# A change to a kernel

A Trainium2 kernel in raw Bass. Each change is traced through the code before it is run; then its result is given, and at the end why.

## The inputs

From the reference program:

~~~python
D_MODEL = 1024
BATCH = 1
SEQ = 128
DEPTH = 2
DEC_BATCH = 1
DEC_SEQ = 128
PAST_LEN = 128
GRID_W = 64
A_HEADS = 8
A_KV_HEADS = 2
A_HEAD_DIM = 64
A_WINDOW = 128
A_BLOCK = 128
ROPE_BASE = 10000.0
B_HEADS = 4
B_HEAD_DIM = 64
B_DECAY_RANK = 64
B_AAA_RANK = 64
B_GATE_RANK = 128
B_GN_EPS = 64e-5
C_HEADS = 4
C_KEY_DIM = 32
C_VAL_DIM = 64
C_GATE_RANK = 16
C_GATE_NORM = 16.0
C_CHUNK = 64
D_FF = 2816
N_EXPERTS = 8
TOP_K = 2
D_FF_EXPERT = 3584
LN_EPS = 1e-5
DN_ALPHA = (2.0 * DEPTH) ** 0.25
DN_BETA = (8.0 * DEPTH) ** -0.25
A_Q_W = A_HEADS * A_HEAD_DIM
A_KV_W = A_KV_HEADS * A_HEAD_DIM
B_W = B_HEADS * B_HEAD_DIM
C_K_W = C_HEADS * C_KEY_DIM
C_V_W = C_HEADS * C_VAL_DIM
IN_SPLITS = (A_Q_W, A_KV_W, A_KV_W, B_W, B_W, B_W, C_K_W, C_K_W, C_V_W, C_V_W, D_MODEL, D_MODEL, D_MODEL)
IN_W = sum(IN_SPLITS)
NEG_INF = -1e30
F32 = jnp.float32
kernel_name = "hybrid_prefix_swa_rwkv7_gla_diffusion_step"
~~~

The reference program's inputs, by name, type and shape:

~~~text
x_prompt: float32 [1, 128, 1024]
x_sample: float32 [1, 128, 1024]
cache_attn_k: float32 [1, 2, 128, 2, 64]
cache_attn_v: float32 [1, 2, 128, 2, 64]
state_rwkv: float32 [1, 2, 2, 4, 64, 64]
state_gla: float32 [1, 2, 2, 4, 32, 64]
c: float32 [1, 1024]
c_ctx: float32 [1024]
w_ada: float32 [2, 1024, 6144]
b_ada: float32 [2, 6144]
w_in: float32 [2, 1024, 5376]
attn_sink: float32 [2, 8]
rwkv_w0: float32 [2, 2, 256]
rwkv_w_a: float32 [2, 2, 1024, 64]
rwkv_w_b: float32 [2, 2, 64, 256]
rwkv_a0: float32 [2, 2, 256]
rwkv_a_a: float32 [2, 2, 1024, 64]
rwkv_a_b: float32 [2, 2, 64, 256]
rwkv_g_a: float32 [2, 1024, 128]
rwkv_g_b: float32 [2, 128, 256]
rwkv_k_k: float32 [2, 256]
rwkv_k_a: float32 [2, 256]
rwkv_r_k: float32 [2, 4, 64]
rwkv_ln_g: float32 [2, 256]
rwkv_ln_b: float32 [2, 256]
gla_gate_a: float32 [2, 2, 1024, 16]
gla_gate_b: float32 [2, 2, 16, 128]
gla_gate_bias: float32 [2, 2, 128]
gla_norm_g: float32 [2, 64]
w_up_a: float32 [2, 512, 1024]
w_up_b: float32 [2, 256, 1024]
w_up_c: float32 [2, 256, 1024]
w_out: float32 [2, 1024, 1024]
ln1_g: float32 [2, 1024]
ln1_b: float32 [2, 1024]
ln2_g: float32 [2, 1024]
ln2_b: float32 [2, 1024]
ffn_w_gate: float32 [1, 1024, 2816]
ffn_w_up: float32 [1, 1024, 2816]
ffn_w_down: float32 [1, 2816, 1024]
moe_router: float32 [1, 1024, 8]
moe_w_gate: float32 [1, 8, 1024, 3584]
moe_w_up: float32 [1, 8, 1024, 3584]
moe_w_down: float32 [1, 8, 3584, 1024]
~~~

## The kernel

This version passes the check below. Parts that the changes do not touch are left out, as marked.

~~~python
from contextlib import ExitStack
import numpy as np
import concourse.bass as bass
from concourse import mybir
ALU = mybir.AluOpType
ACT = mybir.ActivationFunctionType
AX = mybir.AxisListType
F32 = mybir.dt.float32
U32 = mybir.dt.uint32
I32 = mybir.dt.int32
P = 128
D = 1024
KC = D // P
TOK = 2 * P
L = 2
TW = 256
RING = 6
FF = 2816
FFE = 3584
NE = 8
DENSE_UNITS = FF // TW
EXPERT_UNITS = FFE // TW
# ... lines 23 to 37 left out
LN_EPS = 1e-5
# ... lines 39 to 41 left out
H = P // 2
HALVES = [slice(0, H), slice(H, P)]
# ... lines 44 to 47 left out
ADA_TILES = 6 * D // TW
ADA_FIRST = ADA_TILES // 3
EARLY = [f"ada{n}" for n in range(ADA_FIRST, ADA_TILES)]
# ... lines 51 to 57 stand in the diff
MIX_TILES = [len(m) for m in MIX]
MIX_BASE = [0, MIX_TILES[0], sum(MIX_TILES)]
CST = {}
MOE_TABLES = 664
def build_constants():
    t = np.arange(P)
    row, col = t[:, None], t[None, :]
    parts = []
    def add(name, a):
        CST[name] = (sum(x.shape[1] for x in parts), a.shape[1])
        parts.append(a.astype(np.float32))
# ... lines 69 to 76 left out
    first, second = row < 64, row >= 64
# ... lines 78 to 99 left out
    add("hm64", (t[:, None] // 64 == np.arange(2)[None]))
    add("hm32", (t[:, None] // 32 == np.arange(4)[None]))
    add("iota", np.broadcast_to(t, (P, P)))
    add("ln_eps", np.full((P, 1), LN_EPS))
# ... lines 104 to 109 stand in the diff
    ctx = ExitStack()
    with ctx:
        def sb(name, shape, dt=F32):
            return ctx.enter_context(nc.sbuf_tensor(name, shape, dt))
        used_names = {}
        def sem(name):
            if name not in used_names:
                used_names[name] = ctx.enter_context(nc.semaphore(name))
            return used_names[name]
# ... lines 119 to 126 left out
        hT = sb("hT", [P, KC, TOK])
# ... lines 128 to 140 left out
        glb = sb("glb", [32, 256])
        s0r = sb("s0r", [P, 4, 64])
        s0g = sb("s0g", [P, 2, 64])
        kcT = sb("kcT", [P, P])
        vc = sb("vc", [P, P])
        router = sb("router", [P, KC, NE])
# ... lines 147 to 153 stand in the diff
        passes_i = sb("passes_i", [P, OVER + 2], I32)
        fstate = sb("fstate", [P, 2, 2, P])
        gstate = rowbuf
        bank = [ctx.enter_context(nc.psum_tensor(f"bank{i}", [P, 512], F32)) for i in range(8)]
        def ada_rows(n):
            return bank[0][32 * (n % 4):32 * (n % 4) + 32, 0:TW]
        def C(name):
            a, n = CST[name]
            return cst[:, a:a + n]
        def shaped(v, shape):
            names = "abcdef"[:len(shape)]
            if len(shape) < 2:
                return v
            return v.rearrange(f"p ({' '.join(names)}) -> p {' '.join(names)}",
                               **{k: n for k, n in zip(names[:-1], shape[:-1])})
        def carver(area, size, start=0):
            at = [start]
            def cut(*shape):
                a, n = at[0], int(np.prod(shape))
                assert a + n <= size, (a, n, size)
                at[0] = a + n
                return shaped(area[:, a:a + n], shape)
            return cut
        def bk(i, *shape):
            return shaped(bank[i][:, 0:int(np.prod(shape))], shape)
        cut = carver(mixer, 8192)
# ... lines 180 to 186 left out
        cut = carver(wide, WIDE)
# ... lines 188 to 191 left out
        cut = carver(work, WORK)
# ... lines 193 to 196 left out
        cut = carver(wide, WIDE)
# ... lines 198 to 208 left out
        cut = carver(wide, WIDE, shared)
# ... lines 210 to 213 left out
        cut = carver(work, WORK)
# ... lines 215 to 218 left out
        oc, gsq = cut(512), cut(512)
        sg = carver(wide, WIDE)(2 * len(GATES) - 8, TOK)
# ... lines 221 to 230 stand in the diff
        late_sum += [wide[:, LATE_SLOTS * SLOT + 512 * t:LATE_SLOTS * SLOT + 512 * t + 512] for t in range(6)]
        late_sum += [work[:, 6400 + 512 * t:6912 + 512 * t] for t in range(4)]
        cut = carver(work, WORK)
        hid, sgt = [cut(2, TOK) for _ in range(2)], [cut(2, TOK) for _ in range(2)]
        moe_ring = area[:, 0:MOE_RING * SLOT].rearrange("p (s n) -> p s n", s=MOE_RING)
        accT = carver(area, RING * SLOT + WORK + WIDE, MOE_RING * SLOT)(KC, TOK)
        cut = carver(mixer, 8192)
        hN, xg, selT = cut(2, D), [cut(KC, P) for _ in range(4)], [cut(TOK) for _ in range(4)]
        sel, selg = [cut(2, P) for _ in range(2)], [cut(2, P) for _ in range(2)]
        cut = carver(hT[:, :, :].rearrange("p c n -> p (c n)"), KC * TOK)
        mhid, mhidT, msig = ([cut(TW) for _ in range(2)] for _ in range(3))
        cut = carver(cst, CST["spare"][0] + MOE_TABLES, CST["lv0T0"][0])
# ... lines 243 to 245 left out
        cut = carver(cst, CST["mask0"][0], CST["tri0"][0])
        lg, top8, idxf, gts, pick2, member, slotno = (cut(2, NE) for _ in range(7))
        gap, key, sorted_key, orderf, crowded = cut(2, 2), cut(NE), cut(NE), cut(NSP), cut(NSP)
        ranked, product, excess = cut(NE, NE), cut(2, NE, NE), cut(2, NSP)
        cut = carver(cst, CST["mask0"][0] + 4 * P, CST["mask0"][0] + P)
# ... lines 251 to 261 left out
        def slot2(s):
            return ring[:, s, :].rearrange("p (c n) -> p c n", c=2)
# ... lines 264 to 292 left out
            evac_at[name] = (EVAC[name], n[EVAC[name]])
        EV_ACT, EV_DVE = n["act"], n["dve"]
# ... lines 295 to 307 stand in the diff
            return len(PASSES[q]) == 1
        def unit_tiles(q, i, k):
# ... lines 310 to 329 left out
        def wait_used(eng, q, i, k):
            eng.wait_ge(sem("moe_used"), tile_at[unit_tiles(q, i, k)[-1]] + 1)
# ... lines 332 to 355 left out
        def over_passes(eng):
            eng.wait_ge(sem("passes_known"), 1)
            return eng.value_load(passes_i[0:1, 0:1], min_val=1, max_val=1 + OVER)
        @block.sync
        def _(sp):
# ... lines 361 to 382 left out
            def mixer_tiles(l):
                for i, name in enumerate(MIX[l]):
# ... lines 385 to 393 left out
                    else:
                        sp.wait_ge(sem("dense_gu_used" if s % 3 < 2 else "dense_d_used"),
                                   DENSE_UNITS if s < 3 else DENSE_UNITS - 1)
                    full = sem(f"full{s}")
                    if name in EARLY:
                        n = int(name[3:])
                        src = ins["ada"][n // ADA_TILES, n % ADA_TILES]
                    else:
                        src = weight_tile(l, name)
                    sp.dma_start(ring[:, s, :], src).then_inc(full, 16)
# ... lines 404 to 435 left out
            def moe_load(slot, expert, u, k, full):
                src = moe[:, k, bass.ds(expert * EXPERT_UNITS + u, 1)].rearrange("p u n -> p (u n)")
# ... lines 438 to 450 left out
                    sp.wait_ge(sem("ln_var"), 3)
# ... lines 452 to 488 left out
                            .then_inc(sem("kept"), 16)
# ... lines 490 to 492 left out
                                   gstate[32 * h:32 * h + 32, :, 64 * h:64 * h + 64]).then_inc(sem("kept"), 16)
                pool.wait_ge(sem("kept"), 160 * (l + 1))
        @block.tensor
        def _(pe):
# ... lines 497 to 517 left out
            def ada_turn(g):
# ... lines 519 to 522 left out
                cols = bank[1][:, c:c + 16].rearrange("p (k h s) -> p h k s", k=4, h=2)
# ... lines 524 to 527 left out
                last.then_inc(sem("ada_turned"), 1)
# ... lines 529 to 556 left out
                        pe.wait_ge(sem("mod_read"), 1)
                    if l == 0 and name == "gate0":
                        pe.wait_ge(sem("mod_read"), 2)
# ... lines 560 to 579 left out
            def attention_and_inputs(l):
                evacuated(pe, l, "kv")
                if l == 1:
                    pe.wait_ge(sem("mod_read"), 3)
# ... lines 584 to 600 left out
                for n in range(24):
                    src = pL[:, n // 2, P * (n % 2):P * (n % 2) + P] if n < 16 else pP[:, n - 16, :]
# ... lines 603 to 644 left out
            def rwkv_stream(l, st):
# ... lines 646 to 713 left out
                for d in range(2):
                    pe.wait_ge(sem(f"inv_T{d}"), k * LEVELS)
                    for c in range(2):
# ... lines 717 to 719 left out
                        for i in range(2):
                            h = 2 * c + i
                            for x in HALVES:
                                last = mm(bank[2 + d][x, 64 * h:64 * h + 64], AKQ[d][:, c, 0, i, x],
                                          Vn[:, st, 64 * h:64 * h + 64], start=(st == 0), stop=True,
                                          skip_group_check=True)
# ... lines 726 to 736 left out
                for d in range(2):
                    one, two = HALVES[d], HALVES[1 - d]
# ... lines 739 to 743 left out
                for d in range(2):
                    two = HALVES[1 - d]
# ... lines 746 to 751 left out
                for c in range(2):
                    out = bk(6, 2, P)[:, c, :]
                    if st == 1:
                        for d in range(2):
                            mm(out, s0c[:, 2 * d + c, :, :], KR[d][:, c, 1, :], start=(d == 0), stop=False,
                               skip_group_check=True)
# ... lines 758 to 784 left out
            def norm_and_gla(l):
# ... lines 786 to 808 left out
                for x in range(4):
                    for h in range(4):
                        rows = slice(32 * h, 32 * h + 32)
# ... lines 812 to 832 left out
                    last = mm(bk(4, 2, 256)[:, d, :], K2gn[:, d, :], cv[:, 0, :], start=True, stop=True)
                last.then_inc(sem("gs_done"), 1)
# ... lines 835 to 844 stand in the diff
                    if m in (1, 3, 5):
                        last.then_inc(sem("ln_f"), 1)
                return last
            def rows_outer(l, tiles, src, first_bank, ready=None):
                n = 0
                for name in tiles:
                    s, full = fills[(l, name)]
                    pe.wait_ge(sem(f"full{s}"), full)
                    if ready is not None:
                        pe.wait_ge(sem("merged_ready"), ready + n // 2 + 1)
                    if name == "out3":
                        last_rows(lambda m: bk(first_bank + m // 2, 2, TOK)[:, m % 2, :], slot2(s), src[:, n:n + 2, :]).then_inc(sem("tile_used"), 1)
# ... lines 857 to 864 left out
            def merge(l):
# ... lines 866 to 869 left out
                rows_outer(l, ["up_b"], obT, 4)
                pe.wait_ge(sem("up_read"), 2 * l + 1)
# ... lines 872 to 900 stand in the diff
                    acc(bk(2 * par, 2, TOK)[:, h, :], [(slot8(3 * par)[:, c, P * h:P * h + P], hT[:, c, :])
                                                       for c in range(KC)], h_from=h_from if h == 0 else None)
                    if between:
                        between()
                pe.wait_ge(sem(f"full{3 * par + 1}"), k * 16 + DENSE_FULL[3 * par + 1])
                for h in range(2):
                    last = acc(bk(2 * par + 1, 2, TOK)[:, h, :], [(slot8(3 * par + 1)[:, c, P * h:P * h + P], hT[:, c, :])
                                                                  for c in range(KC)])
# ... lines 909 to 946 stand in the diff
                k = DENSE_UNITS // 2
                gate_up(1, k)
                down(0, k, DENSE_UNITS - 2)
                pe.wait_ge(sem("dense_hid"), DENSE_UNITS - 2)
# ... lines 951 to 966 stand in the diff
                    if c % 2 == 0:
                        continue
                    for m in (c - 1, c):
                        for st in range(2):
                            last = nc.tensor.transpose(bk(4 + 2 * st + m // 4, 4, P)[:, m % 4, :],
                                                       hT[:, m, P * st:P * st + P], ident)
# ... lines 973 to 1042 left out
                def down_features(first_bank, par, tile, first, final):
                    for c in range(2):
                        for m in range(KC):
                            for half in range(2):
                                a = P * m + H * half
                                last = mm(bk(first_bank + m // 4, 4, P)[HALVES[half], m % 4, 0:LW],
                                          m2(tile)[:, c, a:a + H], mhid[par][:, P * c:P * c + LW],
                                          start=(first and c == 0 and m % 4 == 0), stop=(final and c == 1),
                                          skip_group_check=True)
# ... lines 1052 to 1088 left out
                def down(q, i):
                    u = unit_at[(q, i)]
                    if i == 0 and q >= 2:
                        pe.wait_ge(sem("moe_added"), added[(q - 2, "y")])
                    if is_wide(q):
                        pe.wait_ge(sem("moe_hid"), u + 1)
                    else:
                        pe.wait_ge(sem("moe_hidT"), narrow_at[(q, i)] + 1)
                    tiles = [wait_tile(t) for t in unit_tiles(q, i, 2)]
                    ends = i == 0, i == EXPERT_UNITS - 1
                    if q == BY_FEATURE:
                        down_features(YBANK[q], u % 2, tiles[0], *ends)
                    elif is_wide(q):
                        down_wide(YBANK[q], u % 2, tiles[0], *ends, places(q))
                    else:
                        down_narrow(YBANK[q], u % 2, tiles, *ends)
# ... lines 1105 to 1108 left out
                def between(m):
                    if m < 3:
                        if m == 0:
                            pe.wait_ge(sem("moe_sel"), 2)
                        for q, part, out in SOON[m]:
                            prepare_part(q, part, out)
                    if m == SUMMED:
                        pe.wait_ge(sem("moe_sums"), 1)
                        turn_sums(by_feature(ysb[YSB[BY_FEATURE]]), YBANK[BY_FEATURE]).then_inc(sem("moe_sums_turned"), 1)
                    for q, part in part_at(m):
                        pe.wait_ge(sem("moe_taken"), 3 * q + part)
                        if part == 0:
                            pe.wait_ge(sem("moe_added"), added_before(m))
                        prepare_part(q, part, 3)
                    for q, b in back_at(m):
                        pe.wait_ge(sem("moe_added"), added_before(m))
                        if b == 0:
                            pe.wait_ge(sem("moe_taken"), taken_before(m))
                        back(q, b, 3)
# ... lines 1128 to 1189 left out
        def _(act):
            af = nc.scalar.activation
            steps = [0]
            def chained(ins):
                steps[0] += 1
                ins.then_inc(sem("act_chain"), 1)
                act.wait_ge(sem("act_chain"), steps[0])
# ... lines 1197 to 1199 left out
            def ada_row(pair):
# ... lines 1201 to 1203 left out
                rows = slice(64 * (pair % 2), 64 * (pair % 2) + 64)
                af(rowbuf[rows, pair // 2 % 2, :], bank[0][rows, 0:TW], ACT.Copy).then_inc(sem("ada_row"), 1)
# ... lines 1206 to 1208 left out
            roots, sums = [0], [0]
            def square_root(buf):
                roots[0] += 1
                sums[0] += 1
                act.wait_ge(sem("root_in"), sums[0])
# ... lines 1214 to 1225 stand in the diff
                    for st in range(2):
                        cols = slice(P * st, P * st + P)
                        last = af(hT[:, m, cols], yLN[:, m, cols], ACT.Identity, bias=hgb[:, n, 1, m, st:st + 1],
# ... lines 1229 to 1232 left out
            def keep_x(n):
                l, half = n // 2, n % 2
                gb = lnp if n == 3 else lna
                for m in range(KC):
                    if m % 2 == 0:
                        act.wait_ge(sem("ln_normed"), 4 * n + m // 2 + 1)
# ... lines 1239 to 1244 left out
            def project(l, names):
                for name in names:
# ... lines 1247 to 1250 left out
                    done = sem("ev_act")
                    if name == "decay_rate":
                        af(tanhT, b[:, 0, :], ACT.Tanh)
                        af(aaT, b[:, 1, :], ACT.Copy).then_inc(done, 1)
                    elif name == "gate_gla":
                        af(sgaT[:], b[:, 0, :], ACT.Sigmoid)
                        af(glaT[:], b[0:32, 1, :], ACT.Copy).then_inc(done, 1)
                    elif name == "cog":
                        af(ogs[:], b, ACT.Sigmoid).then_inc(sem("sig_og"), 1)
                    elif name in GATES:
                        i = GATES.index(name)
                        af(gate_tile(l, i), b, ACT.Sigmoid).then_inc(done, 1)
                    else:
                        dst = {"bv": vT, "cv": cv}[name]
                        af(dst[:], b, ACT.Copy).then_inc(done, 1)
# ... lines 1266 to 1285 left out
            def rwkv(l):
# ... lines 1287 to 1290 left out
                for d in range(2):
                    for c in range(2):
                        af(aT[:, d, c, :], bk(4 + d, 2, TOK)[:, c, :], ACT.Sigmoid,
                           bias=rv[:, l, 2 * d + c:2 * d + c + 1])
                af(gT, bk(6, 2, TOK), ACT.Copy).then_inc(sem("rw_act"), 1)
                project(l, ["cv", "cog"])
                for st in range(2):
# ... lines 1298 to 1309 left out
                    for j in range(1, LEVELS + 1):
                        for d in range(2 if j > 1 else 0):
                            act.wait_ge(sem("inv_turned"), 2 * (LEVELS - 1) * (k - 1) + 2 * (j - 2) + d + 1)
                            af(TmT[d], bk(4 + 3 * d, 4, H), ACT.Copy).then_inc(sem("inv_TT"), 1)
                    for d in range(2):
                        act.wait_ge(sem("x_done"), 2 * (k - 1) + d + 1)
                        af(Xs[d], bank[2 + d][:, 0:256], ACT.Copy).then_inc(sem("xs_ready"), 1)
                    for d in range(2):
                        act.wait_ge(sem("u_done"), 2 * (k - 1) + d + 1)
                        af(nU[d], bank[4 + d][:, 0:256], ACT.Copy, scale=-1.0).then_inc(sem("nu_half"), 1)
                    if l == 0 and st == 1:
                        early_rows(1)
                    for d in range(2):
                        two = HALVES[1 - d]
                        act.wait_ge(sem(f"inv_TP{d}"), k * (LEVELS + 1))
                        af(nU[d][two], bank[4 + d][two, 0:256], ACT.Copy, scale=-1.0).then_inc(sem("nu_ready"), 1)
                    act.wait_ge(sem("y_done"), k)
                    af(yT[:, :, P * st:P * st + P], bk(6, 2, P), ACT.Copy).then_inc(sem("yT_ready"), 1)
                    if l == 0 and st == 0:
                        early_rows(1)
            def norm_and_gla(l):
                act.wait_ge(sem("gabs_ready"), l + 1)
                chained(af(glog, glog, ACT.Exp))
                af(glog, glog, ACT.Ln, bias=1.0).then_inc(sem("gln_ready"), 1)
# ... lines 1334 to 1342 left out
                square_root(gtm)
                project(l, gates[6:])
            def dense_sigmoid(e, r, u, par, first=False):
                act.wait_ge(sem("dense_gu_used"), u + 1)
# ... lines 1347 to 1352 stand in the diff
                    for st in range(2):
                        last = af(hN[:, st, 512 * half:512 * half + 512], bank[4 + 2 * st + half][:, :], ACT.Copy)
# ... lines 1355 to 1374 left out
                def between(m):
                    if m < 3:
                        for q, part, src in SOON[m]:
                            take_part(q, part, src)
                    for q, part in part_at(m):
                        take_part(q, part, 3)
                def static_passes():
                    sigmoid(*UNITS[0])
                    for m, (q, i) in enumerate(UNITS):
                        if not is_wide(q):
                            act.wait_ge(sem("moe_turned"), narrow_at[(q, i)] + 1)
                            af(mhidT[m % 2], bank[2][:, 0:TW], ACT.Copy).then_inc(sem("moe_hidT"), 1)
# ... lines 1387 to 1389 left out
                def looped_pass(j):
# ... lines 1391 to 1396 left out
                    af(selT[LOOP_XG], bank[3][:, 0:TOK], ACT.Copy).then_inc(sem("moe_loop_taken"), 1)
                    def sigmoid_of(i):
# ... lines 1399 to 1401 left out
                        af(msig[i % 2], bank[i % 2][:, 0:TW], ACT.Sigmoid).then_inc(sem("moe_loop_sig"), 1)
                    sigmoid_of(0)
                    for i in range(N):
                        act.wait_ge(sem("moe_loop_turned"), j * N + (i + 1))
                        af(mhidT[i % 2], bank[2][:, 0:TW], ACT.Copy).then_inc(sem("moe_loop_hidT"), 1)
# ... lines 1407 to 1411 left out
                with act.Fori(0, over_passes(act)) as j:
                    looped_pass(j)
            for l in range(L):
                attention(l)
                rwkv(l)
# ... lines 1417 to 1423 stand in the diff
        @block.vector
        def _(dve):
            v = nc.vector
            steps = [0]
            def chained(ins):
                steps[0] += 1
                ins.then_inc(sem("dve_chain"), 1)
                dve.wait_ge(sem("dve_chain"), steps[0])
            mul = lambda o, a, b: v.tensor_tensor(o, a, b, ALU.mult)
            add = lambda o, a, b: v.tensor_tensor(o, a, b, ALU.add)
            sub = lambda o, a, b: v.tensor_tensor(o, a, b, ALU.subtract)
# ... lines 1435 to 1437 left out
            def over(a, n, axis=1):
                x = a.unsqueeze(axis)
                shape = list(x.shape)
                shape[axis] = n
                return x.to_broadcast(shape)
            roots = [0]
            def finish_root(buf):
                roots[0] += 1
                dve.wait_ge(sem("root_out"), roots[0])
                chained(v.reciprocal(buf, buf))
            def inverse_root(buf, source, eps):
                v.tensor_scalar(buf, source, eps, None, ALU.add).then_inc(sem("root_in"), 1)
                finish_root(buf)
# ... lines 1451 to 1457 stand in the diff
            def take_modulations(l, c0, c1, source):
                chained(add(mod[:, l, c0:c1, :], shaped(source[:, 0:2 * (c1 - c0)], (c1 - c0, 2)),
                            over(bada[:, l, c0:c1], 2, 2)))
                for a in (8, 32):
                    if c0 <= a < c1:
# ... lines 1463 to 1469 stand in the diff
                        sh, sc = mod[:, 0, m, st:st + 1], mod[:, 0, 8 + m, st:st + 1]
                        last = scaled(hT[:, m, P * st:P * st + P], xT[:, m, P * st:P * st + P], sc, sh)
# ... lines 1472 to 1482 left out
            def project(l, names):
                for name in names:
# ... lines 1485 to 1490 left out
                    elif name == "kv":
                        if l > 0:
                            dve.wait_ge(sem("kept"), 160 * l)
# ... lines 1494 to 1505 left out
            def attention(l):
# ... lines 1507 to 1539 left out
                mul(pL, pL, over(den[:, 8:16], 256, 2)).then_inc(sem("probs_ready"), 1)
# ... lines 1541 to 1573 left out
            def rwkv_stream(l, st):
                k = 2 * l + st + 1
                cols = slice(P * st, P * st + P)
# ... lines 1577 to 1608 left out
                for j in range(1, LEVELS + 1):
                    n = (k - 1) * (LEVELS + 1) + j
                    for d in range(2):
                        dve.wait_ge(sem(f"inv_MT{d}"), n)
                        mul(Pm[d], bk(2 + 3 * d, 4, H), over(C(f"lv{j}"), 4)).then_inc(sem(f"inv_P{d}"), 1)
                    for d in range(2):
                        dve.wait_ge(sem(f"inv_TP{d}"), n)
                        T = Tm[d] if j < LEVELS else TmT[d]
                        sub(T, T, bk(3 + 3 * d, 4, H)).then_inc(sem(f"inv_T{d}"), 1)
# ... lines 1618 to 1625 left out
                for d in range(2):
                    two = HALVES[1 - d]
                    dve.wait_ge(sem(f"inv_MT{d}"), k * (LEVELS + 1))
                    v.tensor_copy(Ws[d][two], bk(6 + d, 4, H)[two]).then_inc(sem(f"inv_P{d}"), 1)
# ... lines 1630 to 1637 left out
            def norm_and_gla(l):
# ... lines 1639 to 1644 left out
                sub(glog, gtm, glog).then_inc(sem("gabs_ready"), 1)
                dve.wait_ge(sem("gn_sum"), 2 * l + 2)
                v.tensor_scalar(rtmp2, bk(3, 2, TOK), GN_EPS, None, ALU.add).then_inc(sem("root_in"), 1)
                dve.wait_ge(sem("gln_ready"), l + 1)
                sub(glog, gtm, glog).then_inc(sem("glog_ready"), 1)
# ... lines 1650 to 1658 left out
                for st in range(2):
                    for d in range(2):
                        x = 2 * st + d
                        cols = slice(P * st, P * st + P)
# ... lines 1663 to 1691 left out
            def merge(l):
                evacuated(dve, l, "gate11")
                for br, tile in enumerate(["up_a1", "up_b", "up_c"]):
# ... lines 1695 to 1697 left out
                    for b in range(4):
                        ps = bk((4 if br == 1 else 0) + b, 2, TOK)
                        last = mul((merged if br == 0 else mtmp)[:, 2 * b:2 * b + 2, :], ps, gate_tile(l, 4 * br + b))
                        if br == 2:
                            chained(last)
                            two = merged[:, 2 * b:2 * b + 2, :]
# ... lines 1704 to 1710 left out
            def layer_norm(n, last_norm=False):
# ... lines 1712 to 1716 left out
                for m in range(KC):
# ... lines 1718 to 1721 left out
                    elif m == 6 and not last_norm:
                        dve.wait_ge(sem("dense_d_used"), DENSE_UNITS)
                    for st in range(2):
                        cols = slice(P * st, P * st + P)
                        last = v.scalar_tensor_tensor(yLN[:, m, cols], f(m, cols),
                                                      mod[:, l, 24 * half + 16 + m, st:st + 1], xT[:, m, cols],
# ... lines 1728 to 1743 stand in the diff
                        cols = slice(P * st, P * st + P)
# ... lines 1745 to 1750 stand in the diff
                    dve.wait_ge(sem("dense_d_used"), u - 1)
                chained(mul(sgt[par], sgt[par], bk(2 * par, 2, TOK)))
                mul(hid[par], sgt[par], bk(2 * par + 1, 2, TOK)).then_inc(sem("dense_hid"), 1)
            def late_products(t):
                dve.wait_ge(sem(f"full{RING + t % LATE_SLOTS}"), 16 * (t // LATE_SLOTS + 1))
                w, total = late_w[t % LATE_SLOTS], shaped(late_sum[t], (2, TW))
# ... lines 1757 to 1759 left out
                            dve.wait_ge(sem("dve_chain"), steps[0] - 1)
# ... lines 1761 to 1766 left out
                            last.then_inc(sem("dve_chain"), 1)
# ... lines 1768 to 1770 left out
            def select_pass(q):
# ... lines 1772 to 1780 left out
                else:
# ... lines 1782 to 1785 left out
                    last = mul(halves[1], halves[0], gate.unsqueeze(3).to_broadcast([P, 2, 2, 64]))
                last.then_inc(sem("moe_sel"), 1)
            def by_rank(table, source):
                chained(mul(product, source.unsqueeze(2).to_broadcast([P, 2, NE, NE]),
                            ranked.unsqueeze(1).to_broadcast([P, 2, NE, NE])))
                chained(v.tensor_reduce(table, product, AX.X, ALU.add))
# ... lines 1792 to 1798 stand in the diff
                chained(last)
                for st in range(2):
                    last = v.max_index(idxu[:, st, :], top8[:, st, :], lg[:, st, :])
                sub(gap[:, 0, :], top8[:, :, 1], top8[:, :, 0]).then_inc(sem("gap_ready"), 1)
# ... lines 1803 to 1808 left out
                add(member, lg, pick2).then_inc(sem("member_ready"), 1)
# ... lines 1810 to 1863 left out
            def experts():
# ... lines 1865 to 1880 left out
                def add_part(q, b, src):
                    dve.wait_ge(sem("moe_back"), 4 * q + b + 1)
                    two = accT[:, 2 * b:2 * b + 2, :]
                    last = v.tensor_copy(two, bk(src, 2, TOK)) if q == 0 else add(two, two, bk(src, 2, TOK))
                    last.then_inc(sem("moe_added"), 1)
                def between(m):
                    if m == 2:
                        spilled()
                    for q in CHOSEN:
                        if CHOSEN[q] == m:
                            select_pass(q)
                    if m == SUMMED:
                        wait_used(dve, BY_FEATURE, EXPERT_UNITS - 1, 2)
                        take_sums(by_feature(ysb[YSB[BY_FEATURE]]), YBANK[BY_FEATURE]).then_inc(sem("moe_sums"), 1)
                    for q in TAKEN:
                        if TAKEN[q] == m:
                            if q == BY_FEATURE:
                                dve.wait_ge(sem("moe_sums_turned"), 1)
                            take_pass(q)
                    for q, b in back_at(m):
                        add_part(q, b, 3)
                def looped_pass(j):
# ... lines 1903 to 1909 left out
                    for i in range(N):
                        par = i % 2
                        dve.wait_ge(sem("moe_loop_sig"), j * N + (i + 1))
                        mul(msig[par], msig[par], bank[par][:, 0:TW]).then_inc(sem("moe_loop_step"), 1)
                        dve.wait_ge(sem("moe_loop_step"), j * (N + 1) + (i + 2))
                        mul(mhid[par], msig[par], bank[par][:, TW:2 * TW]).then_inc(sem("moe_loop_hid"), 1)
                    dve.wait_ge(sem("moe_used"), j * N_LOOP + (N_TILES + N_LOOP))
                    take_y(ysb[LOOP_YSB], LOOP_YBANK).then_inc(sem("moe_loop_added"), 1)
                    for b in range(4):
                        dve.wait_ge(sem("moe_loop_back"), j * 4 + (b + 1))
                        two = accT[:, 2 * b:2 * b + 2, :]
                        add(two, two, bk(BACK_BANKS[b], 2, TOK)).then_inc(sem("moe_loop_added"), 1)
# ... lines 1922 to 1931 left out
            for l in range(L):
# ... lines 1933 to 1936 left out
                rwkv_inputs(l)
                for st in range(2):
                    rwkv_stream(l, st)
# ... lines 1940 to 1946 stand in the diff
                merge(l)
                layer_norm(2 * l)
                if l == 0:
                    for t in LATE_START:
                        late_products(t)
                    for u in range(DENSE_UNITS):
                        dense_hidden(0, u, u, u % 2, u < 2)
                        for t in LATE_OF_UNIT[u]:
                            late_products(t)
                    dve.wait_ge(sem("ada_turned"), ADA_TILES // 4 + 1)
                    take_modulations(1, 0, 16, bank[3])
# ... lines 1958 to 1964 stand in the diff
                    route()
                    experts()
                    layer_norm(3, last_norm=True)
def lay_out(x):
# ... lines 1969 to 1979 left out
    rows = [chunks(x["rwkv_a0"]).reshape(P, L, 4)]
# ... lines 1981 to 2027 left out
    rows = row_tiles(np.concatenate([up_a, x["w_up_b"], x["w_up_c"], x["w_out"]], 1))
# ... lines 2029 to 2035 left out
def kernel(**inputs):
# ... lines 2037 to 2041 left out
    ins = {n: nc.dram_tensor(f"in_{n}", a.shape, mybir.dt.from_np(a.dtype), kind="ExternalInput").ap()
# ... lines 2043 to 2051 left out
~~~

## The check

Each version is built for the chip and then run in the instruction-level simulator with its race detector on. The run must end, and the outputs must be finite and agree with the reference within bounds. A version can fail by a data race, a semaphore race, a deadlock, NaN or inf, wrong values, a read of memory that it has not written, or a refusal by the build. The simulator fills memory that was never written with NaN and refuses most reads of bytes that still belong to an earlier tile. The race detector takes semaphore waits and drains, with what follows from them, as order. Queue order serves between TensorE's matmuls and transposes, except in the row-tile case below; on another engine it does not order a compute instruction's write after an earlier compute instruction's read, whatever the distance. It also counts as data races, when nothing orders them, two engines on one PSUM bank and 32-partition quadrant, reads included; two matmuls from different row tiles of one tiling mode into one bank and quadrant; and two Pool instructions in which different Q7 cores both read or both write the same 16 partitions, the cores being counted from each operand's start partition. A wait on an engine's compute instruction covers its earlier compute instructions. Most reads of SBUF or PSUM bytes last written under another tensor's name are refused, padding included.

## Change 1, to the kernel above

~~~diff
--- before.py
+++ after.py
@@ -51,7 +51,7 @@
 LATE_SLOTS = 3
 LATE_START = [0, 1]
 LATE_OF_UNIT = [[t for t in range(3 * u + 2, 3 * u + 5) if t < ADA_TILES] for u in range(DENSE_UNITS)]
-LATE_FIRST, LATE_MID = 8, 16
+LATE_GROUPS = ADA_TILES // 4
 MIX = [FIRST + EARLY * (l == 0) + GATES + ["up_a0", "up_a1", "up_b", "up_c"] + [f"out{i}" for i in range(4)]
        for l in range(L)]
 WEIGHTS = FIRST + GATES + ["up_a0", "up_a1", "up_b", "up_c"] + [f"out{i}" for i in range(4)]
@@ -104,6 +104,7 @@
     add("iota8", np.broadcast_to(np.arange(8), (P, 8)))
     add("order8", np.broadcast_to(np.arange(8) - 8.0 * NE * TOK * (np.arange(8) == FIXED), (P, 8)))
     add("sooner", np.broadcast_to((np.arange(NSP)[None, :] < np.arange(NSP)[:, None]).reshape(-1), (P, NSP * NSP)))
+    add("lead4", t[:, None] == 32 * np.arange(4)[None])
     return np.concatenate(parts, 1)
 NCST = build_constants().shape[1]
 def build_program(nc, ins, outs):
@@ -147,7 +148,7 @@
         kT = sb("kT", [P, TOK])
         av = sb("av", [P, 2, P])
         rowbuf = sb("rowbuf", [P, 2, TW])
-        zeros = sb("zeros", [P, 512])
+        picks = sb("picks", [P, 512])
         table_in = sb("table_in", [P, 1])
         idxu = sb("idxu", [P, 3, 8], U32)
         order_i = sb("order_i", [P, NE], I32)
@@ -221,10 +222,12 @@
         early_gates = [kfT[:, :, :], decay_rate[:, :, :], shaped(wbB[:, :], (2, TOK)), shaped(abB[:, :], (2, TOK))]
         def gate_tile(l, i):
             if l == 1 and i == 4:
-                return shaped(zeros[:, :], (2, TOK))
+                return shaped(picks[:, :], (2, TOK))
             return early_gates[i] if i < 4 else sg[:, 2 * i - 8:2 * i - 6, :]
         cut = carver(work, WORK)
-        merged, mtmp, yLN, rstd = cut(KC, TOK), cut(KC, TOK), cut(KC, TOK), cut(TOK)
+        merged, mtmp, yLN = cut(KC, TOK), cut(KC, TOK), cut(KC, TOK)
+        lnmean, lnvar, msq = cut(H), cut(H), cut(H)
+        MEAN_BANK = [5, 5, 0, 5]
         cut = carver(wide, WIDE)
         late_w = [cut(KC, TW) for _ in range(LATE_SLOTS)]
         late_sum = [mixer[:, 512 * t:512 * t + 512] for t in range(14)]
@@ -295,13 +298,6 @@
         def evacuated(eng, l, name):
             who, k = evac_at[name]
             eng.wait_ge(sem(f"ev_{who}"), (EV_ACT if who == "act" else EV_DVE) * l + k)
-        def dense_loop(eng, unit):
-            for par in range(2):
-                unit(0, par, par, par, True)
-            with eng.Fori(1, DENSE_UNITS // 2) as i:
-                for par in range(2):
-                    unit(0, i * 2 + par, i * 2 + par, par)
-            unit(0, DENSE_UNITS - 1, DENSE_UNITS - 1, 0)
         def places(q):
             return CAP[PASSES[q][0]] if len(PASSES[q]) == 1 else P
         def is_wide(q):
@@ -835,10 +831,8 @@
                 pe.wait_ge(sem("gsq_ready"), l + 1)
                 mm(bank[5][:, :], C("blkm"), gsq, start=True, stop=True).then_inc(sem("gms_done"), 1)
                 next_gates(6 if l == 0 else 1)
-            def last_rows(out, weights, x, between=None):
+            def last_rows(out, weights, x):
                 for m in range(KC):
-                    if between:
-                        between()
                     for c in range(2):
                         last = mm(out(m), weights[:, c, P * m:P * m + P], x[:, c, :],
                                   start=False, stop=(c == 1), skip_group_check=True)
@@ -872,29 +866,51 @@
                 rows_outer(l, ["up_c"], ocT, 0)
                 pe.wait_ge(sem("up_read"), 2 * l + 2)
                 rows_outer(l, [f"out{i}" for i in range(4)], merged, 4, ready=4 * l)
-            def late_rows(t0, t1):
-                for t in range(t0, t1):
+            def late_rows(g):
+                for t in range(4 * g, 4 * g + 4):
                     pe.wait_ge(sem("late_used"), t + 1)
-                    cols = bank[3 if t < LATE_FIRST else 2][:, 4 * t:4 * t + 4].rearrange("p (h s) -> p h s", h=2)
+                    rows, total = slice(32 * (t % 4), 32 * (t % 4) + 32), shaped(late_sum[t], (2, TW))
                     for st in range(2):
-                        for h in range(2):
-                            for x in range(2):
-                                a = 256 * st + P * h + H * x
-                                last = mm(cols[HALVES[x], h, st:st + 1], late_sum[t][:, a:a + H], C("ones")[:, 0:1],
-                                          start=True, stop=True)
-                    if t + 1 in (LATE_FIRST, ADA_TILES):
-                        last.then_inc(sem("ada_turned"), 1)
+                        last = mm(bank[2][rows, 0:TW], picks[:, 32 * st:32 * st + 32], total[:, st, :],
+                                  start=(st == 0), stop=(st == 1))
+                last.then_inc(sem("late_sum"), 1)
+            def late_turn(g):
+                pe.wait_ge(sem("late_row"), g + 1)
+                cols = bank[3][:, 16 * g:16 * g + 16].rearrange("p (k h s) -> p h k s", k=4, h=2)
+                for h in range(2):
+                    for x in range(2):
+                        a = P * h + H * x
+                        last = mm(cols[HALVES[x], h], rowbuf[:, g % 2, a:a + H], C("rows8"), start=True, stop=True)
+                if g in (1, LATE_GROUPS - 1):
+                    last.then_inc(sem("ada_turned"), 1)
             def layer_norm(n):
-                for b, src, ready, done in ((0, yLN, "ln_y", "ln_mean"), (1, mtmp, "ln_sq", "ln_var")):
-                    if n == 1 and b == 1:
-                        late_rows(LATE_MID, LATE_MID + 1)
-                    for m in range(KC):
-                        if m % 2 == 0:
-                            pe.wait_ge(sem(ready), 4 * n + m // 2 + 1)
-                        last = mm(bank[b][:, 0:TOK], C("mean_d"), src[:, m, :], start=(m == 0), stop=(m == KC - 1))
-                    last.then_inc(sem(done), 1)
-                if n == 1:
-                    late_rows(LATE_MID + 1, ADA_TILES)
+                def strips(out, src, m):
+                    for g in range(4):
+                        a = 32 * g
+                        last = mm(out[a:a + 32], C("mean_d")[:, a:a + 32], src[:, m, 2 * a:2 * a + H],
+                                  start=(m == 0), stop=(m == KC - 1), skip_group_check=True)
+                    return last
+                def spread(out, rows):
+                    for g in range(4):
+                        last = mm(out[:, H * g:H * g + H], C("lead4")[:, g:g + 1].to_broadcast([P, P]), rows,
+                                  start=True, stop=True)
+                    last.then_inc(sem("ln_spread"), 1)
+                for c in range(5):
+                    if c < 4:
+                        pe.wait_ge(sem("ln_y"), 4 * n + c + 1)
+                        for m in (2 * c, 2 * c + 1):
+                            last = strips(bank[0][:, TOK:TOK + H], yLN, m)
+                        if c == 3:
+                            last.then_inc(sem("ln_mean"), 1)
+                    if c > 0:
+                        pe.wait_ge(sem("ln_sq"), 4 * n + c)
+                        for m in (2 * c - 2, 2 * c - 1):
+                            last = strips(bank[1][:, 0:H], mtmp, m)
+                last.then_inc(sem("ln_var"), 1)
+                pe.wait_ge(sem("ln_mean_in"), n + 1)
+                spread(bank[MEAN_BANK[n]], lnmean)
+                pe.wait_ge(sem("ln_rstd"), n + 1)
+                spread(bank[1][:, TOK:2 * TOK], lnvar)
             def gate_up(par, k, h_from=None, between=None):
                 pe.wait_ge(sem(f"full{3 * par}"), k * 16 + DENSE_FULL[3 * par])
                 for h in range(2):
@@ -909,38 +925,39 @@
                     if between and h == 0:
                         between()
                 last.then_inc(sem("dense_gu_used"), 1)
-            def down(par, k, hid_count, final=False, between=None):
+            def down(par, k, hid_count, first=False, final=False, between=None):
                 pe.wait_ge(sem(f"full{3 * par + 2}"), k * 16 + DENSE_FULL[3 * par + 2])
                 pe.wait_ge(sem("dense_hid"), hid_count)
                 if final:
-                    last_rows(lambda m: bk(4 + m // 2, 2, TOK)[:, m % 2, :], slot2(3 * par + 2), hid[par],
-                              between).then_inc(sem("dense_d_used"), 1)
+                    last_rows(lambda m: bk(4 + m // 2, 2, TOK)[:, m % 2, :], slot2(3 * par + 2),
+                              hid[par]).then_inc(sem("dense_d_used"), 1)
                     return
                 for c in range(2):
                     for m in range(KC):
                         last = mm(bk(4 + m // 2, 2, TOK)[:, m % 2, :], slot2(3 * par + 2)[:, c, P * m:P * m + P],
-                                  hid[par][:, c, :], start=False, stop=False, skip_group_check=True)
+                                  hid[par][:, c, :], start=(first and c == 0 and m % 2 == 0), stop=False,
+                                  skip_group_check=True)
                         if between and m % 3 == 2:
                             between()
                 last.then_inc(sem("dense_d_used"), 1)
             def dense_mixer():
-                pe.wait_ge(sem("ln_y"), 4)
-                for b in range(4):
-                    mm(bank[4 + b][:, :], zeros[:, 0:P], zeros[:, :], start=True, stop=False,
-                       skip_group_check=True)
                 gate_up(0, 1, h_from=4)
                 def turn(i):
                     for par in (1, 0):
                         if par == 0 or not isinstance(i, int):
                             pe.wait_ge(sem("dense_hid"), i * 2 + (0 if par else 1))
                         gate_up(par, i + (1 if par else 2))
-                        down(1 - par, i + 1, i * 2 + (1 if par else 2))
+                        down(1 - par, i + 1, i * 2 + (1 if par else 2), first=(par == 1 and isinstance(i, int)))
                 done = [0]
                 def next_late():
-                    if done[0] == 0:
+                    g = done[0]
+                    done[0] += 1
+                    if g == 0:
                         pe.wait_ge(sem("dense_hid"), DENSE_UNITS - 1)
-                    late_rows(done[0], done[0] + 1)
-                    done[0] += 1
+                    if 0 < g <= LATE_GROUPS:
+                        late_turn(g - 1)
+                    if g < LATE_GROUPS:
+                        late_rows(g)
                 turn(0)
                 with pe.Fori(1, DENSE_UNITS // 2 - 1) as i:
                     turn(i)
@@ -951,16 +968,15 @@
                 gate_up(0, k + 1, between=next_late)
                 next_late()
                 down(1, k, DENSE_UNITS - 1, between=next_late)
-                assert done[0] == LATE_FIRST
-                down(0, k + 1, DENSE_UNITS, final=True, between=next_late)
-                assert done[0] == LATE_MID
+                assert done[0] > LATE_GROUPS
+                down(0, k + 1, DENSE_UNITS, final=True)
             def expert_mixer():
                 for c in range(KC):
                     pe.wait_ge(sem("h_ready" if c % 2 == 0 else "h_act"), (12 if c % 2 == 0 else 8) + c // 2 + 1)
                     for st in range(2):
                         for x in range(2):
                             a = P * st + H * x
-                            last = mm(bank[st][HALVES[x], 0:NE], hT[:, c, a:a + H], router[:, c, :],
+                            last = mm(bank[2 + st][HALVES[x], 0:NE], hT[:, c, a:a + H], router[:, c, :],
                                       start=(c == 0), stop=(c == KC - 1))
                     if c == KC - 1:
                         last.then_inc(sem("logits_done"), 1)
@@ -1214,12 +1230,10 @@
                 af(buf, buf, ACT.Sqrt).then_inc(sem("root_out"), 1)
             def layer_norm(n):
                 for c in range(4):
-                    act.wait_ge(sem("ln_centered"), 4 * n + c + 1)
+                    act.wait_ge(sem("ln_y"), 4 * n + c + 1)
                     af(mtmp[:, 2 * c:2 * c + 2, :], yLN[:, 2 * c:2 * c + 2, :], ACT.Square).then_inc(sem("ln_sq"), 1)
                 af(table_in[:], C("ln_eps"), ACT.Sqrt)
-                act.wait_ge(sem("ln_var"), n + 1)
-                roots[0] += 1
-                af(rstd, bank[1][:, 0:TOK], ACT.Sqrt, bias=C("ln_eps")).then_inc(sem("root_out"), 1)
+                square_root(lnvar)
                 for c in range(4 if n < 3 else 0):
                     m = 2 * c + 1
                     act.wait_ge(sem("ln_normed"), 4 * n + c + 1)
@@ -1347,6 +1361,11 @@
                 if not first:
                     act.wait_ge(sem("dense_hid"), u - 1)
                 af(sgt[par], bk(2 * par, 2, TOK), ACT.Sigmoid).then_inc(sem("dense_sig"), 1)
+            def late_row(g):
+                if g == 0:
+                    act.wait_ge(sem("kept"), 160)
+                act.wait_ge(sem("late_sum"), g + 1)
+                af(rowbuf[:, g % 2, :], bank[2][:, 0:TW], ACT.Copy).then_inc(sem("late_row"), 1)
             def experts():
                 for half in range(2):
                     act.wait_ge(sem("hN_done"), half + 1)
@@ -1417,7 +1436,16 @@
                 norm_and_gla(l)
                 layer_norm(2 * l)
                 if l == 0:
-                    dense_loop(act, dense_sigmoid)
+                    for u in range(2):
+                        dense_sigmoid(0, u, u, u, True)
+                    with act.Fori(1, DENSE_UNITS // 2) as i:
+                        for par in range(2):
+                            dense_sigmoid(0, i * 2 + par, i * 2 + par, par)
+                    for g in range(3):
+                        late_row(g)
+                    dense_sigmoid(0, DENSE_UNITS - 1, DENSE_UNITS - 1, 0)
+                    for g in range(3, LATE_GROUPS):
+                        late_row(g)
                 else:
                     experts()
                 layer_norm(2 * l + 1)
@@ -1451,7 +1479,7 @@
             v.memset(cS[:], 0.0).then_inc(sem("silu_c"), 1)
             dve.wait_ge(sem("sig_c"), 1)
             mul(cS[:, :, 0:2], cS[:, :, 0:2], cT[:]).then_inc(sem("silu_c"), 1)
-            v.memset(zeros[:], 0.0)
+            v.memset(picks[:, 0:64], 0.0)
             dve.wait_ge(sem("params_in"), 4 * 16)
             for l in range(L):
                 v.tensor_scalar(omk[:, l, :], rv[:, l, 6:8], -1.0, 1.0, ALU.mult, ALU.add)
@@ -1463,7 +1491,7 @@
                         chained(v.tensor_scalar(mod[:, l, a:a + 8, :], mod[:, l, a:a + 8, :], 1.0, None, ALU.add))
             dve.wait_ge(sem("ada_turned"), ADA_FIRST // 4)
             take_modulations(0, 0, 16, bank[1])
-            v.memset(zeros[:, 0:1], 0.0).then_inc(sem("mod_read"), 1)
+            v.memset(picks[:, 0:1], 1.0).then_inc(sem("mod_read"), 1)
             def modulate_input():
                 for m in range(KC):
                     for st in range(2):
@@ -1728,16 +1756,15 @@
                                                       ALU.mult, ALU.add)
                     if m % 2 == 1:
                         last.then_inc(sem("ln_y"), 1)
-                dve.wait_ge(sem("ln_mean"), n + 1)
-                for c in range(4):
+                def center(c):
                     two = yLN[:, 2 * c:2 * c + 2, :]
-                    sub(two, two, over(bank[0][:, 0:TOK], 2)).then_inc(sem("ln_centered"), 1)
-                finish_root(rstd)
-                for c in range(4):
+                    sub(two, two, over(bank[MEAN_BANK[n]][:, 0:TOK], 2)).then_inc(sem("ln_centered"), 1)
+                def normalize(c):
+                    dve.wait_ge(sem("ln_centered"), 4 * n + c + 1)
                     two = yLN[:, 2 * c:2 * c + 2, :]
-                    mul(two, two, over(rstd, 2)).then_inc(sem("ln_normed"), 1)
+                    mul(two, two, over(bank[1][:, TOK:2 * TOK], 2)).then_inc(sem("ln_normed"), 1)
                     if last_norm:
-                        continue
+                        return
                     dve.wait_ge(sem("ln_normed"), 4 * n + c + 1)
                     m = 2 * c
                     for st in range(2):
@@ -1745,6 +1772,23 @@
                         last = scaled(hT[:, m, cols], yLN[:, m, cols], hgb[:, n, 0, m, st:st + 1],
                                       hgb[:, n, 1, m, st:st + 1])
                     last.then_inc(sem("h_ready"), 1)
+                dve.wait_ge(sem("ln_mean"), n + 1)
+                v.tensor_copy(lnmean, bank[0][:, TOK:TOK + H]).then_inc(sem("ln_mean_in"), 1)
+                dve.wait_ge(sem("ln_mean_in"), n + 1)
+                chained(mul(msq, lnmean, lnmean))
+                dve.wait_ge(sem("ln_var"), n + 1)
+                chained(sub(lnvar, bank[1][:, 0:H], msq))
+                v.tensor_scalar(lnvar, lnvar, 0.0, LN_EPS, ALU.max, ALU.add).then_inc(sem("root_in"), 1)
+                dve.wait_ge(sem("ln_spread"), 2 * n + 1)
+                center(0)
+                roots[0] += 1
+                dve.wait_ge(sem("root_out"), roots[0])
+                v.reciprocal(lnvar, lnvar).then_inc(sem("ln_rstd"), 1)
+                for c in range(1, 4):
+                    center(c)
+                dve.wait_ge(sem("ln_spread"), 2 * n + 2)
+                for c in range(4):
+                    normalize(c)
             def dense_hidden(e, r, u, par, first=False):
                 dve.wait_ge(sem("dense_sig"), u + 1)
                 if not first:
@@ -1792,7 +1836,7 @@
             def route():
                 dve.wait_ge(sem("logits_done"), 1)
                 for st in range(2):
-                    last = v.tensor_copy(lg[:, st, :], bank[st][:, 0:NE])
+                    last = v.tensor_copy(lg[:, st, :], bank[2 + st][:, 0:NE])
                 chained(last)
                 for st in range(2):
                     last = v.max(top8[:, st, :], lg[:, st, :])
@@ -1940,7 +1984,7 @@
                 if l == 0:
                     dve.wait_ge(sem("ada_turned"), ADA_TILES // 4)
                     take_modulations(0, 16, 48, bank[1])
-                    v.memset(zeros[:, 0:1], 0.0).then_inc(sem("mod_read"), 1)
+                    v.memset(picks[:, 33:34], 1.0).then_inc(sem("mod_read"), 1)
                     chained(v.tensor_scalar(lna[:], lnp[:], ALPHA, None, ALU.mult))
                     fuse_modulations(0)
                 norm_and_gla(l)
@@ -1958,7 +2002,7 @@
                     fuse_modulations(1)
                     layer_norm(1)
                     dve.wait_ge(sem("ada_turned"), ADA_TILES // 4 + 2)
-                    take_modulations(1, 16, 48, bank[2][:, 32:])
+                    take_modulations(1, 16, 48, bank[3][:, 32:])
                     v.memset(table_in[:], 0.0).then_inc(sem("mod_read"), 1)
                     fuse_modulations(2)
                 else:
~~~

### Trace

1. Hunks, in the diff's order.
- Constants: `LATE_GROUPS = ADA_TILES // 4` replaces `LATE_FIRST, LATE_MID`; ADA_TILES = 6*1024/256 = 24, so 6 groups. `lead4` is a new constant, and `zeros` becomes `picks`.
- Work area: `rstd` (256) gives way to `lnmean`, `lnvar`, `msq` (64 each); `MEAN_BANK = [5, 5, 0, 5]`. `dense_loop` goes.
- PE: `late_rows(g)` sums into bank 2, and `late_turn(g)` turns rows into bank 3. `layer_norm` uses strips in banks 0 and 1, then spreads. `down` gains `first`; the zeroing matmuls and their `ln_y` wait go. Router logits move to banks 2 and 3.
- ACT: squares wait on `ln_y`; `square_root(lnvar)`; new `late_row`, interleaved with the dense sigmoids.
- DVE: partial memsets of `picks`, reordered layer norm, logits read from `bank[2 + st]`, last modulations read from `bank[3][:, 32:]`.

2. `picks`: does every byte have a writer before use? `v.memset(picks[:, 0:64], 0.0)` comes first, then ones at column 0 (`mod_read` 1) and column 33 (`mod_read` 2). PE waits for `mod_read` 2 at gate0 of layer 0, long before `late_rows`. The stationary slices are `picks[:, 0:32]` and `picks[:, 32:64]`, so nothing outside 0:64 is read. At st=0 the sum goes to row 0 of the strip, at st=1 to row 1. Layer 1's gate 4 rewrites all 512 columns from ACT, which has by then waited for `late_sum` 6, hence after PE's reads. These bytes are sound.

3. Layer-norm data. Strip g puts tokens 64g to 64g+63 on partitions 32g to 32g+31, because `2*a` = 64g. `lead4` selects row 32g, and spread fills columns 64g to 64g+63. The arithmetic is a mean, and a mean of squares less the squared mean, clamped at zero. The quadrants' start flags at m=0 do not disturb each other: the Trainium skill's PSUM page makes the zero region per bank and quadrant. Values hold.

4. Layer-norm order. Does centering overwrite `yLN` while ACT squares it? DVE waits for `ln_var`, PE gives that after `ln_sq` 4n+4, and ACT gives that after reading. `spread(bank[MEAN_BANK[n]], lnmean)` waits for `ln_mean_in`. For n=2 it lands in bank 0, whose strip DVE has already copied. For bank 5, DVE's reads of the old sums precede `ln_y` 4n+4, which PE has waited for. `spread` into bank 1 waits for `ln_rstd`, after DVE's read of `bank[1][:, 0:H]`. DVE then reads bank 1 during `normalize` while logits go to banks 2 and 3, so those are disjoint.

5. The removed `pe.wait_ge(sem("ln_y"), 4)` in `dense_mixer`: what still guards banks 4 to 7? PE's own layer norm waits for the same value at c=3, and the first `down` waits for `dense_hid`, which DVE signals after its centering. For `first`, start is set at c=0 on even m, once per bank. That covers the removed zero matmuls.

6. Late groups against ACT. DENSE_UNITS = 11, k = 5. `gate_up(0, 6, between=next_late)` calls next_late twice in its first loop and once in its second, so g=0, 1, 2; the bare call is g=3; `down(1, ...)` calls at m=2 and 5 for two c, so g=4 to 7. The assertion 8 > 6 holds. g=0 waits for `dense_hid` 10, so unit 9 no longer needs banks 2 and 3. Each later `late_rows(g)` follows `late_turn(g-1)`, which waits for `late_row` g, so ACT has left bank 2.

7. Does that deadlock? ACT runs `late_row` 0 to 2 before sigmoid 10; besides `kept` 160 these need only late_sum 1 to 3, given at g=0, 1, 2, before `dense_gu_used` 11. `late_row(3)` needs `late_rows(3)`, issued at g=3. `late_used` comes from products of units up to 7 (3*7+2 = 23). No cycle. `rowbuf` shares storage with `gstate`; ACT waits for `kept` 160 before the first write.

8. Bank 3 against DVE. The removed line wrote `bank[3 if t < LATE_FIRST else 2]`: the first eight tiles in bank 3, the rest in bank 2. The new one is `cols = bank[3][:, 16 * g:16 * g + 16]` for all six groups. After g=1's turn, `if g in (1, LATE_GROUPS - 1)` increments `ada_turned` to 7. DVE's unchanged lines are `dve.wait_ge(sem("ada_turned"), ADA_TILES // 4 + 1)` and `take_modulations(1, 0, 16, bank[3])`: a read of columns 0 to 31 of bank 3 on all partitions, started on the value 7.

9. Is anything holding PE off bank 3 until that read ends? Turn 1 runs at g=2. Turn 2, columns 32 to 47, runs at g=3 after `late_row` 3; turn 3 in `down(1)` after `late_row` 4; turns 4 and 5 after 5 and 6. `late_row` is signalled by ACT, whose waits there are `kept`, `late_sum` (from PE), `dense_gu_used` and, in sigmoid 10, `dense_hid` 9. DVE's read comes after it has signalled `dense_hid` 11. PE's `down(1)` waits only for `dense_hid` 10, and the first wait for 11 is the final `down`, after all turns. Even 11 would precede the read in DVE's queue. So turns 2 to 5 have no order with the read either way.

10. Could timing hide it? After sigmoid 10, DVE does two multiplies and then reads, while ACT does rows 3 to 5 and PE does the turns and most of `down(1)`: the same stretch of time. The columns differ, but the Trainium skill says a different address in the same bank and quadrant still collides, and the check counts PE against DVE on one bank and quadrant without regard to columns. The turns write both halves, so all four quadrants are touched.

11. The rest, briefly. The later `take_modulations(1, 16, 48, bank[3][:, 32:])` waits for 8, given by turn 5, the last write, so it is ordered. Logits in banks 2 and 3 come in layer 1 after `h_ready`, behind DVE's earlier reads. `to_broadcast` on the stationary operand is a zero step in a free dimension; nothing printed forbids it.

12. Weighing: one unordered pair is left, DVE's read of bank 3 after `ada_turned` 7 against `late_turn` 2 to 5 on the same bank. The old split over two banks kept them apart, and no wait replaces it. Data values, space and waits elsewhere close. The forecast is a PSUM bank conflict reported as a data race.

Verdict before the run: it fails with a data race (chance of passing: 5 in 100).

### Result

The version failed with a data race.

~~~text
PsumBankConflict: PSUM bank conflict (core 0): DVE READ(bank3) and the earlier PE WRITE(bank3) both use PSUM bank 3, partitions 0-31, and nothing orders them: the earlier instruction is PE instruction #2150 and engine DVE is only synchronized with PE instructions through #2147.
Prior Instruction I-4876 :  PE Matmult out=[dt.float32@bank3_set+34:[[512, 64], [4, 4], [1, 2]]] in=[dt.float32@cst_set:[[4483, 128], [1, 8]], dt.float32@rowbuf_set+128:[[512, 128], [1, 64]]] start_tensor_calc=True stop_tensor_calc=True tile_size=(128, 64) tile_position=(0, 0) 
Current Instruction I-14052 : DVE TensorTensor wait:S[ada_turned]>=7 out=[dt.float32@mod_set+96:[[192, 128], [1, 32]]] in=[dt.float32@bank3_set:[[512, 128], [1, 32]], dt.float32@bada_set+48:[[96, 128], [1, 16], [0, 2]]] op=AluOpType.add  update:S[dve_chain]++1
~~~

## Trying a fix

Steps 8 to 10 found this fault: DVE's `take_modulations(1, 0, 16, bank[3])` (I-14052) waits for `ada_turned` 7, given at turn 1, while the write I-4876 at bank3+34, in columns 32 to 47, is turn 2. The first read has to wait for the last turn; one read of all 96 columns there also keeps bank 3 out of layer 1.

~~~diff
--- before.py
+++ after.py
@@ -882,5 +882,5 @@
                         a = P * h + H * x
                         last = mm(cols[HALVES[x], h], rowbuf[:, g % 2, a:a + H], C("rows8"), start=True, stop=True)
-                if g in (1, LATE_GROUPS - 1):
+                if g == LATE_GROUPS - 1:
                     last.then_inc(sem("ada_turned"), 1)
             def layer_norm(n):
@@ -1999,9 +1999,7 @@
                             late_products(t)
                     dve.wait_ge(sem("ada_turned"), ADA_TILES // 4 + 1)
-                    take_modulations(1, 0, 16, bank[3])
+                    take_modulations(1, 0, 48, bank[3])
                     fuse_modulations(1)
                     layer_norm(1)
-                    dve.wait_ge(sem("ada_turned"), ADA_TILES // 4 + 2)
-                    take_modulations(1, 16, 48, bank[3][:, 32:])
                     v.memset(table_in[:], 0.0).then_inc(sem("mod_read"), 1)
                     fuse_modulations(2)
~~~

Value 7 now comes only from turn 5, so all writes of bank 3 precede DVE's read. PE's turns need ACT's rows and `dense_hid` 10, both independent of that read, so no cycle forms. The 96 columns match six groups of 16. The remaining risk is a fault that this one hid, likely in the layer norms of n = 1 to 3, where DVE reads bank 1 while PE may start left-out projections; passing is the likelier end. Chance of passing: 80 in 100.

The patched version passed the check.

The pass confirms that `ada_turned` 7, now given at the last turn, orders DVE's read behind all six turns; the patched version was not run on a chip. It cures the fault and gives up the early read beside turns 2 to 5. Bank 3 is not kept "out of layer 1": the logits still use `bank[2 + st]`. Merging the reads was not tested alone. A new signal from the early read, awaited before turn 2, would order the pair too; it was not tried.

## Why change 1 failed

The deciding rule is the check's, and the Trainium skill's PSUM page has it too: two engines on one PSUM bank and quadrant need an order, whatever the columns. Before the change, tiles from `LATE_FIRST` on went to bank 2, so the early read of bank 3 met no later turn.

The fault is one that a chip can meet: an overlap raises `PSUM_COLLISION`, and the reader mostly gets wrong data. Whether the two overlap in time was not measured.

The trace in hindsight. Steps 8 and 9 decided it, and they hold: the early value is given after turn 1, and neither PE's next turns nor DVE's read waits for the other. Step 10 rightly set the differing columns aside.

Step 7's `kept` ordering rests partly on left-out lines, and step 11 closed the broadcast operand on nothing printed forbidding it. The patched version keeps both and passed the check, which does not show how a chip behaves.

To carry over. When a change gathers outputs from two PSUM banks into one while a semaphore still announces the first part early, check that the early reader is ordered against later TensorE writes to the same bank and quadrant, even at other columns.
